# A change to a kernel

A Trainium2 kernel in Tile for eight cores. Each change is traced through the code before it is run; then its result is given, and at the end why.

## The inputs

From the reference program:

~~~python
D_MODEL = 1024
BATCH = 1
SEQ = 512
DEPTH = 2
CONV_CH = 512
N_HEADS = 8
HEAD_DIM = 64
ATTN_CH = N_HEADS * HEAD_DIM
D_MIX = CONV_CH + ATTN_CH
D_IN = 2 * CONV_CH + 3 * ATTN_CH
CONV_K = 31
GRID_W = 64
WIN_R = 8
WIN_C = 16
Q_CB = 16
N_CB = GRID_W // Q_CB
BAND_C = Q_CB + WIN_C
D_FF = 2816
N_EXPERTS = 8
TOP_K = 2
D_FF_EXPERT = 3584
MOE_BLK = 128
N_DENSE = (DEPTH + 1) // 2
N_MOE = DEPTH // 2
D_PLE = 256
LN_EPS = 1e-5
DEEPNORM_ALPHA = (2.0 * DEPTH) ** 0.25
DEEPNORM_BETA = (8.0 * DEPTH) ** -0.25
kernel_name = "hybrid_conformer_natten_moe_deepnorm_encoder"
_drawn_inputs = setup_float32
def setup_float32(seed: int = 0) -> dict:
    key = jax.random.key(0)
    ks = jax.random.split(key, 32)
    f32 = jnp.float32
    nrm = lambda k, shape, s: jax.random.normal(k, shape, f32) * s
    gain = lambda k, shape: 1.0 + 0.02 * jax.random.normal(k, shape, f32)
    return {
        "x": jax.random.normal(ks[0], (BATCH, SEQ, D_MODEL), f32),
        "p": jax.random.normal(ks[1], (DEPTH, BATCH, SEQ, D_PLE), f32),
        "ln_in_g": gain(ks[2], (D_MODEL,)),
        "ln_in_b": nrm(ks[3], (D_MODEL,), 0.02),
        "w_in": nrm(ks[4], (DEPTH, D_MODEL, D_IN), D_MODEL ** -0.5),
        "b_in": nrm(ks[5], (DEPTH, D_IN), 0.02),
        "conv_w": nrm(ks[6], (DEPTH, CONV_K, CONV_CH), CONV_K ** -0.5),
        "conv_b": nrm(ks[7], (DEPTH, CONV_CH), 0.02),
        "conv_ln_g": gain(ks[8], (DEPTH, CONV_CH)),
        "conv_ln_b": nrm(ks[9], (DEPTH, CONV_CH), 0.02),
        "rpb": nrm(ks[10], (DEPTH, N_HEADS, 2 * WIN_R - 1, 2 * WIN_C - 1), 0.02),
        "w_out": nrm(ks[11], (DEPTH, D_MIX, D_MODEL), D_MIX ** -0.5 * DEEPNORM_BETA),
        "b_out": nrm(ks[12], (DEPTH, D_MODEL), 0.02),
        "ln1_g": gain(ks[13], (DEPTH, D_MODEL)),
        "ln1_b": nrm(ks[14], (DEPTH, D_MODEL), 0.02),
        "ffn_w1": nrm(ks[15], (N_DENSE, D_MODEL, D_FF), D_MODEL ** -0.5),
        "ffn_w3": nrm(ks[16], (N_DENSE, D_MODEL, D_FF), D_MODEL ** -0.5),
        "ffn_w2": nrm(ks[17], (N_DENSE, D_FF, D_MODEL), D_FF ** -0.5 * DEEPNORM_BETA),
        "w_router": nrm(ks[18], (N_MOE, D_MODEL, N_EXPERTS), D_MODEL ** -0.5),
        "moe_w1": nrm(ks[19], (N_MOE, N_EXPERTS, D_MODEL, D_FF_EXPERT), D_MODEL ** -0.5),
        "moe_w3": nrm(ks[20], (N_MOE, N_EXPERTS, D_MODEL, D_FF_EXPERT), D_MODEL ** -0.5),
        "moe_w2": nrm(ks[21], (N_MOE, N_EXPERTS, D_FF_EXPERT, D_MODEL), D_FF_EXPERT ** -0.5 * DEEPNORM_BETA),
        "ple_w": nrm(ks[22], (DEPTH, D_PLE, D_MODEL), D_PLE ** -0.5 * DEEPNORM_BETA),
        "ple_gate_w": nrm(ks[23], (DEPTH, D_MODEL, D_MODEL), D_MODEL ** -0.5),
        "ple_gate_b": nrm(ks[24], (DEPTH, D_MODEL), 0.02),
        "ln2_g": gain(ks[25], (DEPTH, D_MODEL)),
        "ln2_b": nrm(ks[26], (DEPTH, D_MODEL), 0.02),
    }
def setup_float32(seed=0):
    import zlib
    import numpy as np
    out = dict(_drawn_inputs(seed))
    spreads = {}
    factors = {'b_in': 6.306,
     'conv_b': 4.451,
     'conv_ln_g': 4.884,
     'conv_ln_b': 6.48,
     'rpb': 52.245,
     'ple_gate_b': 24.908,
     'b_out': 3.021}
    for name, (base, spread) in spreads.items():
        noise = np.random.default_rng([zlib.crc32(name.encode()), seed]).standard_normal(out[name].shape)
        drawn = base * np.exp(spread * noise) if base else spread * noise
        out[name] = __import__('jax').numpy.asarray(drawn.astype(out[name].dtype))
    for name, factor in factors.items():
        out[name] = (out[name] * factor).astype(out[name].dtype)
    return out
def setup_inputs():
    return {k: jnp.asarray(v).astype(jnp.bfloat16) for k, v in setup_float32(0).items()}
~~~

## The kernel

This version passes the check below. Parts that the changes do not touch are left out, as marked.

~~~python
from contextlib import ExitStack
import numpy as np
import ml_dtypes
import concourse.bass as bass
import concourse.tile as tile
from concourse import mybir
from concourse.kernels.custom_comms.mesh import tile_mesh_allgather_device, tile_mesh_alltoall_device
F32 = mybir.dt.float32
BF = mybir.dt.bfloat16
ALU = mybir.AluOpType
ACT = mybir.ActivationFunctionType
AX = mybir.AxisListType
CORES = ("core_a", "core_b", "hbm")
GROUPS = [list(range(8))]
ALPHA = 4.0 ** 0.25
EPS = 1e-5
NEG = -1e30
def input_shard_spec():
    return {
        "x": (None, CORES, None),
                "conv_w": (None, None, CORES),
        "conv_b": (None, CORES),
# ... lines 23 to 33 left out
def _masks():
# ... lines 35 to 37 left out
    for ty in range(3):
        for c_ in range(16):
            c = blk[ty] * 16 + c_
            w0 = min(max(c - 8, 0), 48)
            for kk in range(32):
                kc = band0[ty] + kk
                if not (w0 <= kc < w0 + 16):
                    for r in range(8):
                        m[(7 - r) * 16 + 15 - c_, ty, :, kk] = NEG
    return m.reshape(128, 768).astype(ml_dtypes.bfloat16)
def kernel(tc, ins, outs):
    with ExitStack() as es:
        _Kernel(tc, ins, outs[0], es).run()
def _inline(nc, arr, name, dt=ml_dtypes.bfloat16):
    return nc.inline_tensor(np.ascontiguousarray(arr).astype(dt), name=name)
class _Kernel:
    def __init__(self, tc, ins, out, es):
        self.tc, self.nc, self.ins, self.out, self.es = tc, tc.nc, ins, out, es
        nc = self.nc
        self.V, self.S, self.G, self.PE, self.SY = nc.vector, nc.scalar, nc.gpsimd, nc.tensor, nc.sync
    def pool(self, name, bufs=1, es=None, **kw):
        return (es or self.es).enter_context(self.tc.tile_pool(name=name, bufs=bufs, **kw))
    def ps(self, shape=(128, 512), dt=F32):
        return self.psum.tile(list(shape), dt, tag="ps", name="ps")
    def sync_dep(self, inst, on):
        self.tc.add_manual_dep(inst.ins, on.ins.name, mybir.DependencyInfo(mybir.DependencyClass.Sync, mybir.DependencyReason.DATA), reason="bulk load pacing")
    def bulk(self, dst, src):
        n = 2
        for _, k in dst.ap:
            n *= k
        self.pend.append((dst, src, n / 3.4e5))
    def window(self, anchor, budget):
        first = True
        chain = []
        while self.pend and budget > 0:
            dst, src, us = self.pend.pop(0)
            budget -= us
            d = self.SY.dma_start(dst, src)
            self.sync_dep(d, chain[-3] if len(chain) >= 3 else anchor)
            chain.append(d)
    def allgather(self, dst, src, pat="R p f -> S p R f"):
        tile_mesh_allgather_device(self.tc, dst, src, pat, replica_groups=GROUPS)
    def alltoall(self, dst, src, pat=None, sizes=None):
        tile_mesh_alltoall_device(self.tc, dst, src, pat, sizes, replica_groups=GROUPS)
    def run(self):
        tc, nc, ins, out = self.tc, self.nc, self.ins, self.out
        V, S, G, PE, SY = self.V, self.S, self.G, self.PE, self.SY
        big = self.pool("big")
        self.keep = self.pool("keep")
        self.work = self.pool("work")
        self.work2 = self.pool("work2", 2)
        self.psum = self.pool("psum", 8, space=bass.MemoryType.PSUM)
        dram = self.pool("dram", 1, space=bass.MemoryType.DRAM)
        keep, ps = self.keep, self.ps
        pid = SY.partition_id()
        self.pend = []
        self.w13a = w13a = big.tile([128, 6, 8, 896], BF, name="w13a", tag="a")
        late0 = big.tile([128, 16384], BF, name="late0", tag="late")
# ... lines 96 to 100 left out
        ca = self.pool("ca", es=esA)
        act = self.pool("act", es=esA)
        wa = self.pool("wa", es=esA)
        wa2 = self.pool("wa2", 2, es=esA)
        esL = ExitStack()
        lw = self.pool("lw", es=esL)
        self.wln = self.work
        x_sb = wa.tile([64, 1024], BF, name="x_sb", tag="yn")
        SY.dma_start(x_sb[:], ins["x"][0])
        ident = self.ident = keep.tile([128, 128], BF, name="ident")
        S.dma_start(ident[:], _inline(nc, np.eye(128, dtype=np.float32), "ident_c")[:, :])
        warm = keep.tile([1, 2], F32, name="warm")
        V.memset(warm[:], 1.0)
# ... lines 114 to 116 left out
        def load_rp(l):
            rp = rps[l] = ca.tile([15, 64], BF, name=f"rp{l}")
            V.memset(rp[:], 0.0)
            SY.dma_start(rp[:, 16:47], ins["rpb"][l, 0])
        def store_rp(l):
            rd = rds[l] = dram.tile([15, 64], BF, name=f"rd{l}")
            SY.dma_start(rd[:], rps[l][:])
        load_rp(0)
        pk1 = ca.tile([98, 128], BF, name="pk1")
        for i, nm in enumerate(("ln_in_g", "ln_in_b")):
            SY.dma_start(pk1[8 * i:8 * i + 8, :], ins[nm][:].rearrange("(c p) -> c p", p=128))
        def load_w_in(l, parts, t=None):
            if t is None:
                t = lw.tile([128, 8, 7, 64], BF, name="w_in_sb", tag="w_in")
            src = ins["w_in"][l].rearrange("(k p) (s c) -> p k s c", p=128, s=5)
            for s_, d in parts:
                SY.dma_start(t[:, :, d, :], src[:, :, s_, bass.ds(pid * 64, 64)])
                if d < 4:
                    G.tensor_copy(t[:, :, d + 1, :], t[:, :, d, :])
            return t
        QKV, GA = ((2, 4), (3, 5), (4, 6)), ((1, 2), (0, 0))
        w_in = load_w_in(0, QKV)
        store_rp(0)
        pk2 = ca.tile([44, 128], BF, name="pk2")
        pk3 = ca.tile([64, 128], BF, name="pk3")
# ... lines 142 to 147 left out
        masks = ca.tile([128, 768], BF, name="masks")
        SY.dma_start(masks[:], _inline(nc, _masks(), "mask_c")[:, :])
        rev = ca.tile([128, 128], BF, name="rev")
        SY.dma_start(rev[:], _inline(nc, np.eye(128)[::-1], "rev_c")[:, :])
        bias8, bts = [], []
        def load_bias(l):
            bt = ca.tile([128, 3, 8, 32], BF, name=f"bt{l}", tag="bt")
            rap = rds[l][:]
            ed = dram.tile([3, 16, 480], BF, name=f"ed{l}")
            for ty, b in enumerate((0, -8, -16)):
                SY.dma_start(ed[ty].rearrange("c (i k) -> c i k", k=32), bass.AP(rap.tensor, rap.offset + 16 + b, [[1, 16], [64, 15], [1, 32]]))
            eap = ed[:]
            for ty in range(3):
                SY.dma_start(bt[:, ty].rearrange("p i k -> p (i k)"), bass.AP(eap.tensor, eap.offset + ty * 7680, [[32, 8], [480, 16], [1, 256]]))
            bts.append(bt)
        def combine_bias(l):
            bt = bts[l]
            b8 = ca.tile([128, 768], BF, name=f"b8{l}")
            V.scalar_tensor_tensor(b8[:], bt[:].rearrange("p a b c -> p (a b c)"), 8.0, masks[:], op0=ALU.mult, op1=ALU.add)
            bias8.append(b8)
# ... lines 168 to 174 left out
        def load_rest():
            for nm, o in offs.items():
                SY.dma_start(pk1[o:o + 16, :], ins[nm].rearrange("l (c p) -> (l c) p", p=128))
            SY.dma_start(pk1[96:98, :], ins["ple_gate_b"][:, :])
            SY.dma_start(wr_b[:], ins["w_router"][0].rearrange("(k p) e -> p k e", p=128))
            SY.dma_start(self.mcst[:], _inline(nc, np.triu(np.ones((64, 64)), 1), "tri_c")[:, :])
            SY.dma_start(self.mcf[:], _inline(nc, f, "mcf_c", np.float32)[:, :])
            SY.dma_start(self.slotid[:], _inline(nc, 1024 + np.arange(128)[:, None] + 128 * np.arange(12)[None, :], "slotid_c", np.float32)[:, :])
            load_rp(1)
            store_rp(1)
        def load_wout(l):
            t = lw.tile([128, 8, 1024], BF, name="w_out_sb", tag="w_out")
            for hf in range(2):
                for q in range(2):
                    self.bulk(t[64 * hf:64 * hf + 64, 4 * q:4 * q + 4], ins["w_out"][l, 512 * hf + 256 * q:512 * hf + 256 * q + 256].rearrange("(r p) n -> p r n", p=64))
            return t
        def load_ffn():
            self.bulk(fw1, ins["ffn_w1"][0].rearrange("(k p) f -> p k f", p=128))
            self.bulk(fw3, ins["ffn_w3"][0].rearrange("(k p) f -> p k f", p=128))
            self.bulk(fw2[:, 0:2], ins["ffn_w2"][0, 0:256].rearrange("(k p) n -> p k n", p=128))
            self.bulk(fw2[0:96, 2], ins["ffn_w2"][0, 256:352])
        def load_ple(l):
            gw = wa.tile([128, 8, 128], BF, name="ple_gw", tag="ple_gw")
            self.bulk(gw[:], ins["ple_gate_w"][l].rearrange("(k p) n -> p k n", p=128))
            pw = wa.tile([128, 2, 128], BF, name="ple_w", tag="ple_w")
            self.bulk(pw[:], ins["ple_w"][l].rearrange("(k p) n -> p k n", p=128))
            pr = wa.tile([128, 4, 256], BF, name="p_rows", tag="p_rows")
            self.bulk(pr[:], ins["p"][l, 0].rearrange("(q p) d -> p q d", p=128))
            return gw, pw, pr
        wr_b = ca.tile([128, 8, 8], BF, name="wr_b")
        def load_w13(e, dst, k0, k1):
            for i, nm in enumerate(("moe_w1", "moe_w3")):
                for kk in range(k0, k1, 3):
                    ke = min(kk + 3, k1)
                    self.bulk(dst[:, kk - k0:ke - k0, e, 448 * i:448 * i + 448],
                              ins[nm][0, e, kk * 128:ke * 128].rearrange("(k p) f -> p k f", p=128))
        ones = self.ones = keep.tile([128, 128], BF, name="ones")
        V.memset(ones[:], 1.0 / 1024)
        onesc = ca.tile([64, 64], BF, name="onesc")
        V.memset(onesc[:], 1.0 / 512)
        one1 = keep.tile([64, 64], BF, name="one1")
        V.memset(one1[:], 1.0)
        self.mcst = keep.tile([64, 64], BF, name="mcst")
        f = np.zeros((64, 256), np.float32)
        e8 = np.arange(8)
        f[:, 0:8] = e8 * 128 + 64
        f[:, 8:15] = [1, -1, 1, -1, 1, -1, 1]
        f[:, 16:24] = 1.0
        f[:, 24:40] = np.arange(16) * 128
        f[:, 40:47] = np.arange(1, 8) * 64
        v4 = np.zeros((64, 8, 2, 4), np.float32)
        v4[..., 0] = np.arange(8)[None, :, None] * 64 + np.arange(2)[None, None, :] * 512
        v4[..., 1] = np.arange(64)[:, None, None]
        v4[..., 3] = 1.0
# ... lines 229 to 231 left out
        self.mcf = keep.tile([64, 256], F32, name="mcf")
        self.iota8 = self.mcf[:, 112:120]
        self.iota128 = self.mcf[:, 128:256]
        self.slotid = keep.tile([128, 12], F32, name="slotid")
        xt = ps((128, 512), BF)
        for c in range(8):
            PE.transpose(xt[:, c * 64:(c + 1) * 64], x_sb[:, c * 128:(c + 1) * 128], ident[0:64, 0:64])
        PV = keep.tile([128, 98], F32, name="PV")
        pt0 = ps((128, 16), BF)
        PE.transpose(pt0[:], pk1[0:16, :], ident[0:16, 0:16])
        V.tensor_copy(PV[:, 0:16], pt0[:])
        x0 = self.work.tile([128, 512], F32, name="x0", tag="xres")
# ... lines 244 to 249 left out
        pt2 = ps((128, 44), BF)
        PE.transpose(pt2[:], pk2[:], ident[0:44, 0:44])
        PC = ca.tile([128, 44], F32, name="PC")
        V.tensor_scalar(PC[:, 0:32], pt2[:, 0:32], 0.5, None, op0=ALU.mult)
        V.tensor_copy(PC[:, 32:44], pt2[:, 32:44])
        hbg = ca.tile([128, 2], F32, name="hbg")
        for l in range(2):
            V.tensor_scalar(hbg[:, l:l + 1], PC[:, 33 + 5 * l:34 + 5 * l], 0.5, None, op0=ALU.mult)
        pt3 = ps((128, 64), BF)
        PE.transpose(pt3[:], pk3[:], ident[0:64, 0:64])
        PW = ca.tile([128, 2, 16], F32, name="PW")
        V.tensor_copy(PW[0:64].rearrange("p l j -> p (l j)"), pt3[0:64].rearrange("p (a b) -> p a b", b=2)[:, :, 0])
        V.tensor_copy(PW[64:128].rearrange("p l j -> p (l j)"), pt3[64:128].rearrange("p (a b) -> p a b", b=2)[:, :, 1])
        I2 = keep.tile([128, 64], BF, name="I2")
        V.tensor_tensor(I2[:], ident[:, 0:64], ident[:, 64:128], op=ALU.add)
        diags = []
        for l in range(2):
            d = ca.tile([128, 16, 64], BF, name=f"diag{l}")
            V.tensor_tensor(d[:], I2[:].unsqueeze(1).to_broadcast([128, 16, 64]),
                            PW[:, l, :].unsqueeze(2).to_broadcast([128, 16, 64]), op=ALU.mult)
            diags.append(d)
        c_ = lambda ap: ap.rearrange("p (c t) -> p c t", c=8)
        bt_ = lambda col: col.unsqueeze(2).to_broadcast([128, 8, 64])
        for l in range(2):
            pv = lambda nm: PV[:, offs[nm] + 8 * l:offs[nm] + 8 * l + 8]
            hT = act.tile([128, 8, 8, 64], BF, name="hT", tag="hT")
            self.allgather(hT[:].rearrange("p r k t -> p r (k t)"), hb[:])
            bcol = lambda s_: PC[:, 32 + 5 * l + s_:33 + 5 * l + s_]
            pqk, pvt, pg, pa = ps(), ps((64, 512)), ps(), ps()
            for k in range(8):
# ... lines 280 to 282 left out
            if l == 0:
                load_rest()
                w_out = load_wout(0)
                load_ffn()
                ple = load_ple(0)
                self.window(pa0, 99)
                load_bias(1)
                for e in range(8):
                    load_w13(e, w13a, 0, 6)
            else:
                ple = load_ple(1)
                self.w13b = big.tile([128, 2, 8, 896], BF, name="w13b", tag="late")
                for e in range(8):
                    load_w13(e, self.w13b, 6, 8)
                self.window(pa0, 14)
            qT = act.tile([64, 4, 8, 16], BF, name="qT", tag="qT")
            S.activation(qT[:].rearrange("p j r c -> p r j c"), pqk[0:64, :].rearrange("p (r j c) -> p r j c", r=8, j=4), ACT.Identity, bias=bcol(2)[0:64])
            kT = act.tile([64, 8, 64], BF, name="kT", tag="kT")
# ... lines 301 to 303 left out
            vT = act.tile([64, 8, 8, 16], BF, name="vT", tag="vT")
            pvr = pvt[:].rearrange("p (r c) -> p r c", r=8)
            V.tensor_copy(vT[:, 0:4].rearrange("p j r c -> p r j c"), pvr.rearrange("p r (j c) -> p r j c", j=4))
            S.copy(vT[:, 4:7].rearrange("p j r c -> p r j c"), pvr[:, :, 8:56].rearrange("p r (j c) -> p r j c", j=3))
            pss = []
            for jj in range(2):
# ... lines 310 to 319 left out
            for jj in range(2):
                mx = wa2.tile([128, 2], F32, name="mx")
                V.reduce_max(mx[:], pss[jj][:].rearrange("p (j f) -> p j f", j=2), axis=AX.X)
                V.tensor_scalar(mx[:], mx[:], -0.125, None, op0=ALU.mult)
                pe = wa2.tile([128, 2, 2, 8, 16], BF, name="pe")
                sm = wa2.tile([128, 2], F32, name="sm")
# ... lines 326 to 337 left out
            tg = wa2.tile([128, 512], F32, name="tg", tag="swt")
            S.activation(tg[:], pg[:], ACT.Tanh, bias=hbg[:, l:l + 1], scale=0.5)
            G.tensor_scalar(tg[:], tg[:], 0.5, 0.5, op0=ALU.mult, op1=ALU.add)
            u = act.tile([128, 544], BF, name="u", tag="u")
# ... lines 342 to 345 left out
            for gi in range(7):
                PE.transpose(pvg[:, gi * 64:(gi + 1) * 64], vT[:, gi].rearrange("p r c -> p (r c)"), ident[0:64, 0:64])
            vg = act.tile([128, 7, 64], BF, name="vg", tag="vg")
            V.tensor_copy(vg[:].rearrange("p a b -> p (a b)"), pvg[:])
            mixs = act.tile([128, 8, 64], BF, name="mixs", tag="mixs")
            po = ps((64, 512))
            pTss = []
            for jj in range(2):
                pT = ps((128, 512), BF)
                for j2 in range(2):
                    for hf in range(2):
                        q = 2 * j2 + hf
                        PE.transpose(pT[:, q * 128:(q + 1) * 128], pes[jj][:, j2, hf].rearrange("p i c -> p (i c)"), ident[:])
                pTs = wa2.tile([128, 512], BF, name="pTs")
                V.tensor_copy(pTs[:], pT[:])
# ... lines 361 to 363 left out
                hj = slice(64 * (j % 2), 64 * (j % 2) + 64)
                PE.matmul(py[hj, :], diags[l][:, j], u[:, 2 * j:2 * j + 512], start=(j < 2), stop=(j >= 14), skip_group_check=True)
            cv = wa2.tile([64, 512], F32, name="cv", tag="swt")
            for a in range(2):
                hs = slice(256 * a, 256 * a + 256)
                S.activation(cv[:, hs], py[64:128, hs], ACT.Identity, bias=PC[0:64, 42 + l:43 + l])
                V.tensor_tensor(mixs[0:64].rearrange("p r t -> p (r t)")[:, hs], py[0:64, hs], cv[:, hs], op=ALU.add)
            for j in range(4):
                halves = ((0, 1), (4, 5), (5, 6), (2, 3))[j]
                for hf in range(2):
                    q = 2 * (j % 2) + hf
                    PE.matmul(po[:, j * 128:(j + 1) * 128], vg[:, halves[hf], :], pTss[j // 2][:, q * 128:(q + 1) * 128], start=(hf == 0), stop=(hf == 1))
            S.activation(mixs[64:128].rearrange("p r (j c) -> p j r c", j=4), po[:].rearrange("p (j r c) -> p j r c", j=4, r=8), ACT.Identity, bias=bcol(4)[0:64])
            mixr = act.tile([128, 8, 64], BF, name="mixr", tag="mixr")
            self.alltoall(mixr[:], mixs[:])
            if l == 0:
                w_in = load_w_in(1, QKV + GA)
            ysq = wa.tile([64, 8, 64], BF, name="ysq")
            S.activation(ysq[:], mixr[0:64], ACT.Square)
            st = ps((64, 128))
            for c in range(8):
                an = PE.matmul(st[:, 0:64], onesc[:], mixr[0:64, c, :], start=(c == 0), stop=(c == 7))
            self.window(an, 12 if l == 0 else 99)
            for c in range(8):
                PE.matmul(st[:, 64:128], onesc[:], ysq[:, c, :], start=(c == 0), stop=(c == 7))
            rstd = self.rstd(st, 64)
            bc = lambda m: m.unsqueeze(1).to_broadcast([64, 4, 64])
            yn = wa.tile([64, 8, 64], F32, name="yn", tag="yn")
            th = wa2.tile([64, 8, 64], F32, name="th", tag="swt")
            mixc = act.tile([128, 8, 64], BF, name="mixc", tag="mixc")
            G.tensor_copy(mixc[64:128], mixr[64:128])
            pm = ps()
            for a in range(2):
                cs = slice(4 * a, 4 * a + 4)
                cb = lambda o: PC[0:64, o + 4 * a:o + 4 * a + 4].unsqueeze(2).to_broadcast([64, 4, 64])
                V.tensor_tensor(yn[:, cs], mixr[0:64, cs], bc(st[:, 0:64]), op=ALU.subtract)
                V.tensor_tensor(yn[:, cs], yn[:, cs], bc(rstd[:]), op=ALU.mult)
                V.tensor_tensor(yn[:, cs], yn[:, cs], cb(8 * l), op=ALU.mult)
                V.tensor_tensor(yn[:, cs], yn[:, cs], cb(16 + 8 * l), op=ALU.add)
                S.activation(th[:, cs], yn[:, cs], ACT.Tanh)
                V.scalar_tensor_tensor(mixc[0:64, cs], th[:, cs], 1.0, yn[:, cs], op0=ALU.add, op1=ALU.mult)
            if l == 0:
                pt1 = ps((128, 98), BF)
                PE.transpose(pt1[:], pk1[:], ident[0:98, 0:98])
                V.tensor_copy(PV[:, 16:98], pt1[:, 16:98])
                V.tensor_scalar(PV[:, 96:98], PV[:, 96:98], 0.5, None, op0=ALU.mult)
            resid = wa.tile([128, 512], F32, name="resid")
            G.tensor_scalar(resid[:], hb[:], ALPHA, None, op0=ALU.mult)
            G.tensor_tensor(c_(resid[:]), c_(resid[:]), bt_(pv("b_out")), op=ALU.add)
            for m in range(8):
                for r in range(8):
                    PE.matmul(pm[:, m * 64:(m + 1) * 64], w_out[:, r, m * 128:(m + 1) * 128], mixc[:, r, :], start=(r == 0), stop=(r == 7))
            x1 = self.work.tile([128, 512], F32, name="x1", tag="xres")
            for a in range(2):
                hs = slice(a * 256, a * 256 + 256)
                V.tensor_tensor(x1[:, hs], pm[:, hs], resid[:, hs], op=ALU.add)
            h1b = self.layernorm(x1, pv("ln1_g"), pv("ln1_b"), want32=(l == 1))
            resid2 = self.work.tile([128, 512], F32, name="resid2")
            gw, pw, prow = ple
            pT2 = act.tile([128, 2, 512], BF, name="pT2", tag="vT")
            ptp = ps((128, 1024), BF)
            for k in range(2):
                for q in range(4):
                    PE.transpose(ptp[:, k * 512 + q * 128:k * 512 + (q + 1) * 128], prow[:, q, k * 128:(k + 1) * 128], ident[:])
            S.copy(pT2[:].rearrange("p a b -> p (a b)"), ptp[:])
            pple = ps()
            for k in range(2):
                PE.matmul(pple[:], pw[:, k], pT2[:, k], start=(k == 0), stop=(k == 1))
            if l == 1:
                esL.close()
                wr = ca.tile([128, 8, 8], F32, name="wr")
                G.tensor_copy(wr[:], wr_b[:])
                recv = self.route(self.h32, h1b, wr)
                slots = self.slots(recv, one1)
            h1T = act.tile([128, 8, 8, 64], BF, name="h1T", tag="hT")
            self.allgather(h1T[:].rearrange("p r k t -> p r (k t)"), h1b[:])
            G.tensor_scalar(resid2[:], h1b[:], ALPHA, None, op0=ALU.mult)
            if l == 0:
                w_out = load_wout(1)
                self.pend = self.pend[-4:] + self.pend[:-4]
                z = late0[:, 12800:14336].rearrange("p (a t) -> p a t", a=3)
                mt = ((0, 128), (128, 128), (256, 96))
                for i, (m0, n) in enumerate(mt):
                    pu, pv3 = ps(), ps()
                    for k in range(8):
                        an = PE.matmul(pu[0:n], fw1[:, k, m0:m0 + n], h1T[:, :, k, :], start=(k == 0), stop=(k == 7))
                    if i == 0:
                        self.window(an, 17)
                    for k in range(8):
                        PE.matmul(pv3[0:n], fw3[:, k, m0:m0 + n], h1T[:, :, k, :], start=(k == 0), stop=(k == 7))
                    t = wa2.tile([128, 512], F32, name="swt")
                    S.activation(t[0:n], pu[0:n], ACT.Tanh, scale=0.5)
                    V.scalar_tensor_tensor(t[0:n], t[0:n], 1.0, pu[0:n], op0=ALU.add, op1=ALU.mult)
                    V.scalar_tensor_tensor(z[0:n, i], t[0:n], 0.5, pv3[0:n], op0=ALU.mult, op1=ALU.mult)
            pgate = ps()
            for k in range(8):
                PE.matmul(pgate[:], gw[:, k], h1T[:, :, k, :], start=(k == 0), stop=(k == 7))
            gsb = wa2.tile([128, 512], F32, name="gsb", tag="swt")
            S.activation(gsb[:], pgate[:], ACT.Tanh, bias=PV[:, 96 + l:97 + l], scale=0.5)
            V.scalar_tensor_tensor(gsb[:], gsb[:], 1.0, pple[:], op0=ALU.add, op1=ALU.mult)
            es_ = act.tile([128, 8, 64], BF, name="es_", tag="u")
            G.tensor_scalar(es_[:].rearrange("p s t -> p (s t)"), gsb[:], 0.5, None, op0=ALU.mult)
            er = act.tile([128, 8, 64], BF, name="er", tag="qT")
            if l == 0:
                for m in range(8):
                    pf = ps()
                    for i, (m0, n) in enumerate(mt):
                        PE.matmul(pf[:], fw2[0:n, i, m * 128:(m + 1) * 128], z[0:n, i], start=(i == 0), stop=(i == 2))
                    dst = fs[:, m // 4, :, (m % 4) * 64:(m % 4) * 64 + 64]
                    if m % 2:
                        S.copy(dst, pf[:].rearrange("p (s t) -> p s t", s=8))
                    else:
                        V.tensor_copy(dst, pf[:].rearrange("p (s t) -> p s t", s=8))
                    if m == 1:
                        self.alltoall(er[:], es_[:])
                    if m == 3:
                        self.alltoall_f(act, fs, 0)
                    if m == 7:
                        self.alltoall_f(act, fs, 1)
                G.tensor_tensor(resid2[:], resid2[:], er[:].rearrange("p s t -> p (s t)"), op=ALU.add)
                psf = ps()
                for a in range(2):
                    for r in range(8):
                        an = PE.matmul(psf[:, a * 256:a * 256 + 256], ident[:], self.fr[:, a, r], start=(r == 0), stop=(r == 7))
                self.window(an, 4)
                combine_bias(1)
# ... lines 490 to 494 left out
            x2 = self.work.tile([128, 512], F32, name="x2", tag="xres")
# ... lines 496 to 499 left out
        oall = big.tile([64, 2, 8, 512], BF, name="oall", tag="late")
        orow = self.work.tile([64, 2, 512], BF, name="orow", tag="lnt")
        for a in range(2):
            pot = ps((64, 512), BF)
            for c in range(4):
                PE.transpose(pot[:, c * 128:(c + 1) * 128], hb[:, (4 * a + c) * 64:(4 * a + c + 1) * 64], ident[:])
            if a:
                V.tensor_copy(orow[:, a], pot[:])
            else:
                S.copy(orow[:, a], pot[:])
            self.allgather(oall[:, a], orow[:, a])
            SY.dma_start(out[0, :, 512 * a:512 * a + 512].rearrange("(r t) d -> t r d", t=64), oall[:, a])
    def alltoall_f(self, act, fs, a):
        if a == 0:
            self.fr = act.tile([128, 2, 8, 256], BF, name="fr", tag="hT")
        self.alltoall(self.fr[:, a], fs[:, a])
    def rows(self, hb, name):
        pot = self.ps((64, 1024), BF)
        for c in range(8):
            self.PE.transpose(pot[:, c * 128:(c + 1) * 128], hb[:, c * 64:(c + 1) * 64], self.ident[:])
        t = self.work.tile([64, 1024], BF, name=name, tag="lnt")
        self.S.copy(t[:, 0:512], pot[:, 0:512])
        self.V.tensor_copy(t[:, 512:1024], pot[:, 512:1024])
        return t
    def rstd(self, st, n):
        V = self.V
        I32 = mybir.dt.int32
        w = self.work2.tile([128, 192], F32, name="rstd")
        v, y, q = (w[0:n, 64 * i:64 * i + 64] for i in range(3))
        self.S.activation(q, st[:, 0:64], ACT.Square)
        V.tensor_tensor(v, st[:, 64:128], q, op=ALU.subtract)
        V.tensor_scalar(v, v, 0.0, EPS, op0=ALU.max, op1=ALU.add)
        V.tensor_scalar(y.bitcast(I32), v.bitcast(I32), -0.5, float(0x5f3759df), op0=ALU.mult, op1=ALU.add)
        for _ in range(2):
            V.tensor_tensor(q, y, y, op=ALU.mult)
            V.scalar_tensor_tensor(q, q, -0.5, v, op0=ALU.mult, op1=ALU.mult)
            V.scalar_tensor_tensor(y, q, 1.5, y, op0=ALU.add, op1=ALU.mult)
        return y
    def layernorm(self, x, gcol, bcol, want32=False):
        V, S, G, PE = self.V, self.S, self.G, self.PE
        c_ = lambda ap: ap.rearrange("p (c t) -> p c t", c=8)
        xs = self.work.tile([128, 8, 2, 64], BF, name="xs")
        xc = c_(x[:])
        st = self.ps((128, 128))
        for a in range(2):
            cs = slice(4 * a, 4 * a + 4)
            V.tensor_copy(xs[:, cs, 0, :], xc[:, cs])
            S.activation(xs[:, cs, 1, :], xc[:, cs], ACT.Square)
        for c in range(8):
            PE.matmul(st[:], self.ones[:], xs[:, c].rearrange("p a t -> p (a t)"), start=(c == 0), stop=(c == 7))
        t = self.work.tile([128, 512], F32, name="lnt")
        hb = self.work2.tile([128, 512], BF, name="hb", tag="hb")
        tcv, hbc = c_(t[:]), c_(hb[:])
        if want32:
            self.h32 = self.work.tile([128, 512], F32, name="h32")
        bc = lambda m: m.unsqueeze(1).to_broadcast([128, 4, 64])
        for a in range(2):
            cs = slice(4 * a, 4 * a + 4)
            bt_ = lambda col: col[:, cs].unsqueeze(2).to_broadcast([128, 4, 64])
            V.tensor_tensor(tcv[:, cs], xc[:, cs], bc(st[:, 0:64]), op=ALU.subtract)
            G.tensor_tensor(tcv[:, cs], tcv[:, cs], bt_(gcol), op=ALU.mult)
        rstd = self.rstd(st, 128)
        for a in range(2):
            cs = slice(4 * a, 4 * a + 4)
            bt_ = lambda col: col[:, cs].unsqueeze(2).to_broadcast([128, 4, 64])
            V.tensor_tensor(tcv[:, cs], tcv[:, cs], bc(rstd), op=ALU.mult)
            if want32:
                V.tensor_tensor(c_(self.h32[:])[:, cs], tcv[:, cs], bt_(bcol), op=ALU.add)
                S.copy(hbc[:, cs], c_(self.h32[:])[:, cs])
            else:
                V.tensor_tensor(hbc[:, cs], tcv[:, cs], bt_(bcol), op=ALU.add)
        return hb
    def route(self, h1, h1b, wr):
        V, S, PE, keep, ps = self.V, self.S, self.PE, self.keep, self.ps
        c_ = h1[:].rearrange("p (c t) -> p c t", c=8)
        pr = ps((64, 8))
        for k in range(8):
            PE.matmul(pr[:], c_[:, k, :], wr[:, k, :], start=(k == 0), stop=(k == 7))
        lg = keep.tile([64, 8], F32, name="lg")
        V.tensor_copy(lg[:], pr[:])
        top = keep.tile([64, 8], F32, name="top")
        V.max(out=top[:], in_=lg[:])
        idx = keep.tile([64, 8], mybir.dt.uint32, name="idx")
        V.max_index(idx[:], top[:], lg[:])
        idf = keep.tile([64, 2], F32, name="idf")
        V.tensor_copy(idf[:], idx[:, 0:2])
        send = keep.tile([64, 32], BF, name="rsend")
# ... lines 587 to 589 left out
        d2 = keep.tile([64, 4], F32, name="d2")
        V.tensor_tensor(d2[:, 0:1], top[:, 1:2], top[:, 0:1], op=ALU.subtract)
        S.activation(d2[:, 1:2], d2[:, 0:1], ACT.Exp)
        V.tensor_scalar(d2[:, 2:3], d2[:, 1:2], 1.0, None, op0=ALU.add)
# ... lines 594 to 596 left out
        recv = keep.tile([64, 8, 32], BF, name="rrecv")
        self.allgather(recv[:], send[:])
        hrow = self.rows(h1b, "hrow")
        self.h1d = self.nc.dram_tensor("h1_rows", [512, 1024], BF)
        self.allgather(self.h1d[:, :], hrow[:], "R t d -> S (R t) d")
        return recv
    def slots(self, recv, one1):
        V, G, PE, keep, ps = self.V, self.G, self.PE, self.keep, self.ps
        NB = 12
        I32 = mybir.dt.int32
        esS = ExitStack()
        B = self.pool("moeS", 1, es=esS, reuse_waits="tile")
        cst = self.mcst
        M = B.tile([64, 8, 8], BF, name="M")
# ... lines 611 to 616 left out
        for r in range(7):
            PE.matmul(prk[:, 8 * (r + 1):64], one1[:], M[:, r, :].unsqueeze(1).to_broadcast([64, 7 - r, 8]), start=False, stop=(r == 6), skip_group_check=True)
        cf = self.mcf
        ebase = cf[:, 0:8]
        thr = cf[:, 40:47]
        b7 = lambda ap: ap.unsqueeze(2).to_broadcast([64, 8, 7])
        T = {nm: B.tile([64, 8], F32, name=nm) for nm in ("hn", "od", "p2", "coi", "cpi", "co", "cp", "g8", "w8", "fx")}
        gt, gs, g7, q7 = (B.tile([64, 8, 7], F32, name=nm) for nm in ("gt", "gs", "g7", "q7"))
        V.tensor_tensor(gt[:], b7(ptot[:]), thr.unsqueeze(1).to_broadcast([64, 8, 7]), op=ALU.is_gt)
        V.reduce_sum(T["hn"][:], gt[:], axis=AX.X)
        G.tensor_tensor(gs[:], gt[:], cf[:, 8:15].unsqueeze(1).to_broadcast([64, 8, 7]), op=ALU.mult)
        V.reduce_sum(T["od"][:], gs[:], axis=AX.X)
        hn, od, p2, coi, cpi, co, cp, g8, w8, fx = (T[nm][:] for nm in ("hn", "od", "p2", "coi", "cpi", "co", "cp", "g8", "w8", "fx"))
        V.tensor_tensor(p2, hn, od, op=ALU.subtract)
        V.tensor_tensor_scan(coi, cf[:, 16:24], od, 0.0, op0=ALU.mult, op1=ALU.add)
        V.tensor_tensor_scan(cpi, cf[:, 16:24], p2, 0.0, op0=ALU.mult, op1=ALU.add)
        sc = B.tile([64, 1], F32, name="sc")
        V.tensor_scalar(sc[:], coi[:, 7:8], 128.0, -2112.0, op0=ALU.mult, op1=ALU.add)
        V.tensor_tensor(g8, cpi, hn, op=ALU.subtract)
        V.tensor_tensor(co, coi, od, op=ALU.subtract)
        V.scalar_tensor_tensor(g7[:], b7(g8), 64.0, thr.unsqueeze(1).to_broadcast([64, 8, 7]), op0=ALU.mult, op1=ALU.add)
        V.tensor_scalar(w8, g8, 64.0, 960.0, op0=ALU.mult, op1=ALU.add)
        V.tensor_scalar(fx, co, 128.0, -64.0, op0=ALU.mult, op1=ALU.add)
        V.tensor_scalar(q7[:], g7[:], sc[:], None, op0=ALU.add)
        V.scalar_tensor_tensor(q7[:], g7[:], 576.0, q7[:], op0=ALU.is_ge, op1=ALU.mult)
        TT = B.tile([64, 8, 8], F32, name="TT")
        V.tensor_copy(TT[:, :, 0], cf[:, 0:8])
        V.tensor_tensor(TT[:, :, 1:8], q7[:], b7(w8), op=ALU.add)
        V.tensor_tensor(fx, fx, TT[:, :, 1], op=ALU.subtract)
        V.tensor_tensor(fx, fx, od, op=ALU.mult)
        V.tensor_tensor(TT[:, :, 1], TT[:, :, 1], fx, op=ALU.add)
        V.tensor_tensor(g7[:], TT[:, :, 1:8], TT[:, :, 0:7], op=ALU.subtract)
        ge7 = B.tile([64, 64, 7], F32, name="ge7")
        V.tensor_tensor(ge7[:], prk[:].unsqueeze(2).to_broadcast([64, 64, 7]), thr.unsqueeze(1).to_broadcast([64, 64, 7]), op=ALU.is_ge)
        gd = ge7[:].rearrange("p (r e) j -> p r (e j)", r=8)
        V.tensor_tensor(gd, gd, g7[:].rearrange("p e j -> p (e j)").unsqueeze(1).to_broadcast([64, 8, 56]), op=ALU.mult)
        sl = B.tile([64, 8, 8], F32, name="sl")
        V.reduce_sum(sl[:].rearrange("p r e -> p (r e)"), ge7[:], axis=AX.X)
        V.tensor_tensor(sl[:], sl[:], prk[:].rearrange("p (r e) -> p r e", r=8), op=ALU.add)
        V.tensor_tensor(sl[:], sl[:], cf[:, 0:8].unsqueeze(1).to_broadcast([64, 8, 8]), op=ALU.add)
        tm = B.tile([64, 8, 2, 8], F32, name="tm")
        V.tensor_tensor(tm[:], recv[:, :, 0:16].rearrange("p r (j e) -> p r j e", j=2),
                        sl[:].unsqueeze(2).to_broadcast([64, 8, 2, 8]), op=ALU.mult)
        slot = B.tile([64, 16], F32, name="slot")
        V.reduce_sum(slot[:], tm[:].rearrange("p r j e -> p (r j) e"), axis=AX.X)
        ge = B.tile([64, 16, NB + 1], F32, name="ge")
        V.tensor_tensor(ge[:], slot[:].unsqueeze(2).to_broadcast([64, 16, NB + 1]),
                        cf[:, 24:25 + NB].unsqueeze(1).to_broadcast([64, 16, NB + 1]), op=ALU.is_ge)
        sb = B.tile([64, 16], F32, name="sb")
        V.reduce_sum(sb[:], ge[:, :, 1:NB], axis=AX.X)
        V.scalar_tensor_tensor(sb[:], sb[:], -128.0, slot[:], op0=ALU.mult, op1=ALU.add)
        As = []
        iob = B.tile([64, 128], BF, name="iob")
        G.tensor_copy(iob[:], self.iota128)
        for q in range(2):
            A = B.tile([64, 8, 128], BF, name=f"A{q}")
# ... lines 673 to 675 left out
        oh = B.tile([64, 16, NB], F32, name="oh")
        V.tensor_tensor(oh[:], ge[:, :, 0:NB], ge[:, :, 1:NB + 1], op=ALU.subtract)
        val = B.tile([64, 16, 4], F32, name="val")
        V.tensor_copy(val[:], cf[:, 48:112].rearrange("p (a b) -> p a b", b=4))
        V.tensor_copy(val[:, :, 2], recv[:, :, 16:18])
        Bt = B.tile([64, 16, NB, 4], BF, name="Bt")
        for q, eng in enumerate((V, G)):
            qs = slice(8 * q, 8 * q + 8)
            eng.tensor_tensor(Bt[:, qs], oh[:, qs].unsqueeze(3).to_broadcast([64, 8, NB, 4]),
                              val[:, qs].unsqueeze(2).to_broadcast([64, 8, NB, 4]), op=ALU.mult)
        pl = ps((128, NB * 4))
        for i in range(16):
            PE.matmul(pl[:], As[i // 8][:, i % 8, :], Bt[:, i].rearrange("p b c -> p (b c)"), start=(i == 0), stop=(i == 15))
        L = keep.tile([128, NB, 4], F32, name="L")
        V.tensor_copy(L[:].rearrange("p b c -> p (b c)"), pl[:])
        dest = B.tile([128, NB], F32, name="dest")
        V.tensor_tensor(dest[:], L[:, :, 0], L[:, :, 1], op=ALU.add)
        tk = B.tile([128, NB], F32, name="tk")
        V.tensor_scalar(tk[:], dest[:], 512.0, -512.0, op0=ALU.is_ge, op1=ALU.mult)
        V.tensor_tensor(tk[:], tk[:], dest[:], op=ALU.add)
        tki = keep.tile([128, NB], I32, name="tki")
        V.tensor_copy(tki[:], tk[:])
        inv = B.tile([128, NB], F32, name="inv")
# ... lines 699 to 701 left out
        dsi = keep.tile([128, NB], I32, name="dsi")
        V.tensor_copy(dsi[:], dest[:])
        NX = 12
        xe = B.tile([1, NX, 8], F32, name="xe")
        xef = B.tile([1, NX + 8], F32, name="xef")
        hx = xef[:, NX:NX + 8]
        io = self.iota128[0:1, 0:8].unsqueeze(2).to_broadcast([1, 8, 8])
        V.tensor_tensor(xe[:, 0:8], io, coi[0:1, :].unsqueeze(1).to_broadcast([1, 8, 8]), op=ALU.is_ge)
        V.reduce_sum(xef[:, 0:8], xe[:, 0:8], axis=AX.X)
        key = B.tile([1, 8], F32, name="key")
        G.tensor_scalar(key[:], cpi[0:1, :], -8.0, coi[0:1, 7:8], op0=ALU.add, op1=ALU.add)
        V.tensor_tensor(xe[:, 0:8], io, key[:].unsqueeze(1).to_broadcast([1, 8, 8]), op=ALU.is_ge)
        V.reduce_sum(hx, xe[:, 0:8], axis=AX.X)
        G.tensor_scalar(hx, hx, -8.0, None, op0=ALU.add)
        V.scalar_tensor_tensor(hx, xef[:, 0:8], 8.0, hx, op0=ALU.is_ge, op1=ALU.mult)
        G.tensor_tensor(xef[:, 0:8], xef[:, 0:8], hx, op=ALU.add)
        G.tensor_scalar(key[:], cpi[0:1, :], 0.5, None, op0=ALU.mult)
        V.tensor_tensor(xe[:, 8:12], self.iota128[0:1, 0:4].unsqueeze(2).to_broadcast([1, 4, 8]),
                        key[:].unsqueeze(1).to_broadcast([1, 4, 8]), op=ALU.is_ge)
        V.reduce_sum(xef[:, 8:12], xe[:, 8:12], axis=AX.X)
        G.tensor_scalar(xef[:, 0:NX], xef[:, 0:NX], 7.0, None, op0=ALU.min)
        xei = keep.tile([1, NX], I32, name="xei")
        G.tensor_copy(xei[:], xef[:, 0:NX])
        ex = [PE.value_load(xei[0:1, i:i + 1], min_val=0, max_val=7) for i in range(2)]
        esS.close()
        return L, tki, dsi, ex, xei
    def moe(self, big, slots, I2):
        tc, nc, V, S, G, PE, SY, keep, ps = self.tc, self.nc, self.V, self.S, self.G, self.PE, self.SY, self.keep, self.ps
        NB = 12
        L, tki, dsi, ex, xei = slots
        B = self.pool("moeB", 1, reuse_waits="tile")
# ... lines 733 to 736 left out
        w2 = [B.tile([112, 8, 4, 512], BF, name="w2h0"), None]
        def load_w2(hf):
            for e in range(8):
                self.bulk(w2[hf][:, e], self.ins["moe_w2"][0, e, :, hf * 512:hf * 512 + 512].rearrange("(i p) n -> p i n", p=112))
        def parts(b):
            if b < 8:
                return (slice(0, 64), bass.ds(ex[b], 1)), (slice(64, 128), bass.ds(b, 1))
            return ((slice(0, 128), bass.ds(ex[b], 1)),)
        zT = B.tile([112, NB, 4, 128], BF, name="zT")
        def gather(b):
            xg = B3.tile([128, 1024], BF, name="xg")
            g = G.indirect_dma_start(out=xg[:], out_offset=None, in_=self.h1d[:, :],
                                     in_offset=bass.IndirectOffsetOnAxis(ap=tki[:, b:b + 1], axis=0))
            pxt = ps((128, 1024), BF)
            for k in range(8):
                PE.transpose(pxt[:, k * 128:(k + 1) * 128], xg[:, k * 128:(k + 1) * 128], self.ident[:])
            xT = B2.tile([128, 8, 128], BF, name="xT")
            S.copy(xT[:].rearrange("p a b -> p (a b)"), pxt[:])
            return xT, g
        def gate_up(b, xT):
            pu, pv = ps((128, 448)), ps((128, 448))
# ... lines 758 to 762 left out
            t = B2.tile([128, 448], F32, name="mt")
            S.activation(t[:], pu[:], ACT.Tanh, scale=0.5)
            V.scalar_tensor_tensor(t[:], t[:], 1.0, pu[:], op0=ALU.add, op1=ALU.mult)
            z = B2.tile([128, 448], BF, name="mz")
            V.scalar_tensor_tensor(z[:], t[:], 0.5, pv[:], op0=ALU.mult, op1=ALU.mult)
            return z
        def z_tr(b, z):
            pz = ps((112, 512), BF)
            for i in range(4):
                an = PE.transpose(pz[:, i * 128:(i + 1) * 128], z[:, i * 112:(i + 1) * 112], self.ident[:])
            V.tensor_copy(zT[:, b].rearrange("p a b -> p (a b)"), pz[:])
            return an
        xT, g0 = gather(0)
        load_w2(0)
# ... lines 777 to 787 left out
        w2[1] = big.tile([112, 8, 4, 512], BF, name="w2h1", tag="late")
        load_w2(1)
        self.window(z14, 99)
        yr = big.tile([128, 2, 8, 512], BF, name="yr", tag="a")
        for hf in range(2):
            scat = []
            Yd = nc.dram_tensor(f"y_rows{hf}", [1024 + 128 * NB, 512], BF)
            for b in range(NB):
# ... lines 796 to 799 left out
                ys = B8.tile([128, 512], BF, name="ys")
# ... lines 801 to 811 left out
        for m in range(8):
            for r in range(8):
                PE.matmul(psf[:, m * 64:(m + 1) * 64], yr[:, m // 4, r, (m % 4) * 128:(m % 4 + 1) * 128], I2[:], start=(r == 0), stop=(r == 7))
        return psf
~~~

## The check

Each version is built for the chip and then run in the instruction-level simulator with its race detector on. The run must end, and the outputs must be finite and agree with the reference within bounds. A version can fail by a data race, a semaphore race, a deadlock, NaN or inf, wrong values, a read of memory that it has not written, or a refusal by the build. The simulator fills memory that was never written with NaN and refuses most reads of bytes that still belong to an earlier tile. Tile gives a tile its slot at its first write; tiles of one tag take their slots in the order in which the code first writes them, while other ready work may be reordered; a deadlock over slots is found when the kernel is built.

## Change 1, to the kernel above

~~~diff
--- before.py
+++ after.py
@@ -378,6 +378,18 @@
             self.alltoall(mixr[:], mixs[:])
             if l == 0:
                 w_in = load_w_in(1, QKV + GA)
+            gw, pw, prow = ple
+            pT2 = act.tile([128, 2, 512], BF, name="pT2", tag="vT")
+            ptp = ps((128, 1024), BF)
+            for k in range(2):
+                for q in range(4):
+                    PE.transpose(ptp[:, k * 512 + q * 128:k * 512 + (q + 1) * 128], prow[:, q, k * 128:(k + 1) * 128], ident[:])
+            S.copy(pT2[:].rearrange("p a b -> p (a b)"), ptp[:])
+            pple = ps()
+            for k in range(2):
+                PE.matmul(pple[:], pw[:, k], pT2[:, k], start=(k == 0), stop=(k == 1))
+            plesb = wa.tile([128, 512], F32, name="plesb")
+            S.copy(plesb[:], pple[:])
             ysq = wa.tile([64, 8, 64], BF, name="ysq")
             S.activation(ysq[:], mixr[0:64], ACT.Square)
             st = ps((64, 128))
@@ -419,16 +431,6 @@
                 V.tensor_tensor(x1[:, hs], pm[:, hs], resid[:, hs], op=ALU.add)
             h1b = self.layernorm(x1, pv("ln1_g"), pv("ln1_b"), want32=(l == 1))
             resid2 = self.work.tile([128, 512], F32, name="resid2")
-            gw, pw, prow = ple
-            pT2 = act.tile([128, 2, 512], BF, name="pT2", tag="vT")
-            ptp = ps((128, 1024), BF)
-            for k in range(2):
-                for q in range(4):
-                    PE.transpose(ptp[:, k * 512 + q * 128:k * 512 + (q + 1) * 128], prow[:, q, k * 128:(k + 1) * 128], ident[:])
-            S.copy(pT2[:].rearrange("p a b -> p (a b)"), ptp[:])
-            pple = ps()
-            for k in range(2):
-                PE.matmul(pple[:], pw[:, k], pT2[:, k], start=(k == 0), stop=(k == 1))
             if l == 1:
                 esL.close()
                 wr = ca.tile([128, 8, 8], F32, name="wr")
@@ -460,7 +462,7 @@
                 PE.matmul(pgate[:], gw[:, k], h1T[:, :, k, :], start=(k == 0), stop=(k == 7))
             gsb = wa2.tile([128, 512], F32, name="gsb", tag="swt")
             S.activation(gsb[:], pgate[:], ACT.Tanh, bias=PV[:, 96 + l:97 + l], scale=0.5)
-            V.scalar_tensor_tensor(gsb[:], gsb[:], 1.0, pple[:], op0=ALU.add, op1=ALU.mult)
+            V.scalar_tensor_tensor(gsb[:], gsb[:], 1.0, plesb[:], op0=ALU.add, op1=ALU.mult)
             es_ = act.tile([128, 8, 64], BF, name="es_", tag="u")
             G.tensor_scalar(es_[:].rearrange("p s t -> p (s t)"), gsb[:], 0.5, None, op0=ALU.mult)
             er = act.tile([128, 8, 64], BF, name="er", tag="qT")
@@ -522,19 +524,12 @@
         self.V.tensor_copy(t[:, 512:1024], pot[:, 512:1024])
         return t
     def rstd(self, st, n):
-        V = self.V
-        I32 = mybir.dt.int32
-        w = self.work2.tile([128, 192], F32, name="rstd")
-        v, y, q = (w[0:n, 64 * i:64 * i + 64] for i in range(3))
+        w = self.work2.tile([128, 128], F32, name="rstd")
+        v, q = w[0:n, 0:64], w[0:n, 64:128]
         self.S.activation(q, st[:, 0:64], ACT.Square)
-        V.tensor_tensor(v, st[:, 64:128], q, op=ALU.subtract)
-        V.tensor_scalar(v, v, 0.0, EPS, op0=ALU.max, op1=ALU.add)
-        V.tensor_scalar(y.bitcast(I32), v.bitcast(I32), -0.5, float(0x5f3759df), op0=ALU.mult, op1=ALU.add)
-        for _ in range(2):
-            V.tensor_tensor(q, y, y, op=ALU.mult)
-            V.scalar_tensor_tensor(q, q, -0.5, v, op0=ALU.mult, op1=ALU.mult)
-            V.scalar_tensor_tensor(y, q, 1.5, y, op0=ALU.add, op1=ALU.mult)
-        return y
+        self.V.scalar_tensor_tensor(v, st[:, 64:128], EPS, q, op0=ALU.add, op1=ALU.subtract)
+        self.G.tensor_scalar(v, v, EPS, -0.5, op0=ALU.max, op1=ALU.pow)
+        return v
     def layernorm(self, x, gcol, bcol, want32=False):
         V, S, G, PE = self.V, self.S, self.G, self.PE
         c_ = lambda ap: ap.rearrange("p (c t) -> p c t", c=8)
@@ -553,12 +548,11 @@
         if want32:
             self.h32 = self.work.tile([128, 512], F32, name="h32")
         bc = lambda m: m.unsqueeze(1).to_broadcast([128, 4, 64])
+        rstd = self.rstd(st, 128)
         for a in range(2):
             cs = slice(4 * a, 4 * a + 4)
-            bt_ = lambda col: col[:, cs].unsqueeze(2).to_broadcast([128, 4, 64])
             V.tensor_tensor(tcv[:, cs], xc[:, cs], bc(st[:, 0:64]), op=ALU.subtract)
-            G.tensor_tensor(tcv[:, cs], tcv[:, cs], bt_(gcol), op=ALU.mult)
-        rstd = self.rstd(st, 128)
+            V.tensor_tensor(tcv[:, cs], tcv[:, cs], gcol[:, cs].unsqueeze(2).to_broadcast([128, 4, 64]), op=ALU.mult)
         for a in range(2):
             cs = slice(4 * a, 4 * a + 4)
             bt_ = lambda col: col[:, cs].unsqueeze(2).to_broadcast([128, 4, 64])
~~~

### Trace

1. The diff, in order.
 - Hunk 1 puts the PLE block (`pT2`, tag "vT"; `ptp` and `pple`, PSUM tag "ps") right after `alltoall(mixr)` and adds `plesb`, [128,512] F32 in `wa`, filled by `S.copy`.
 - Hunk 2 deletes the old block after the first layernorm.
 - Hunk 3 makes the gate product read `plesb` instead of `pple`.
 - Hunk 4 rewrites `rstd`: tile of 128 columns instead of 192, one V instruction, one G instruction with `ALU.pow`, returning `v`.
 - Hunk 5 calls `rstd` earlier in `layernorm` and moves the `gcol` multiply from G to V.

2. Is `prow` written in program order before the new transposes, in layer 0? `load_ple` only appends to `self.pend`; a DMA exists only when `window` pops it. The queue is four `w_out` parts (64·4·1024·2 B, 1.54 us each, 6.2 in all), `fw1` and `fw3` (2.1 each), `fw2` (about 2.1), then `gw` 0.77, `pw` 0.19, `pr` 0.77. That is about 14 us, and `self.window(pa0, 99)` drains it early in the layer. All three are written before the moved reads.

3. Layer 1 is the sharper case: the old reads followed `window(an, 99)`, while the new ones precede it, so only `window(pa0, 14)` can have issued them.
 - Layer 0 then queues 8 experts × 2 matrices × 2 pieces = 32 `w13a` pieces, each 128·3·448·2 = 344064 B, 1.01 us.
 - `window(an, 12)` leaves 0.87 after 11 pieces and pops the 12th: 20 remain.
 - `load_wout(1)` appends four, and `self.pend[-4:] + self.pend[:-4]` moves them to the front. `window(an, 17)` spends 6.17 on them; 10.83 remains, and 11 pieces go: 9 remain.
 - `window(an, 4)` pops 4: 5 remain.
 - Layer 1 appends the three `ple` loads, then 16 `w13b` pieces. `window(pa0, 14)` pops the 5 (5.06), then `gw`, `pw`, `pr` (1.73): 6.79 spent, below 14.

 Thus `pr` is the eighth DMA of that window and precedes the transposes in the code. Lines 490 to 494 are unseen; the count rests on the printed calls.

4. Can those loads form a cycle? Each DMA depends on `pa0` or on `chain[-3]`. The `ple` tags have one slot each; layer 1 writes `gw` after layer 0's `pgate`, and `pw`, `prow` after layer 0's moved block. Those readers are all earlier. The `w13b` pieces that wait for "late" come behind `pr` on the queue, so they do not hold it. No edge returns from the PLE block to its own loads.

5. Tag "vT": the order of first writes is `vT`(0), `pT2`(0), `vT`(1), `pT2`(1), as before. `vT` is last read by the `pvg` transposes, before `po` and before the exchange; `pT2`(0) is last read by the `pple` matmuls. Each new writer waits only for earlier readers. Both occupy 2048 B per partition.

6. PSUM slots: `ptp` is 1024 × 2 B, one bank. The score tiles, `pT`, `py` and `po` are consumed by instructions written before the block. `pple` is one accumulation group over a whole bank, k = 0 with `start`, k = 1 with `stop`; `S.copy` then frees it. Formerly it stayed live up to the gate, through routing in layer 1. The number of simultaneously live banks falls at every later point, and `st` follows in tag order with all its inputs independent of any later tile.

7. `plesb`: it has its own default tag and one slot. S writes all [128,512] before `V.scalar_tensor_tensor(gsb[:], gsb[:], 1.0, plesb[:], ...)`. Layer 1's copy waits for layer 0's product, long past. Both V inputs now lie in SBUF at partition 0, so the quadrant warning on two SBUF inputs in the Trainium skill's page "VectorE: DVE Perf Modes" does not apply. `ple` is still unpacked into `gw` ahead of `pgate`.

8. Space: does the growth fit? `plesb` adds 2048 B; `rstd` gives back 2 × 256 = 512 B; net 1536 B. Estimate in bytes while `lw` is open: `big` 86016 + 32768; `work` about 10240; `work2` 3584 before; `keep` about 3600; `ca` about 12300; `act` about 17900; `wa` about 9700; `wa2` about 8300; `lw` 7168 + 16384. That is about 208000 before and 209500 after, against about 208 KiB. Close to the limit, and tiles in the omitted lines are not counted, so an exact sum cannot be formed; the printed ones fit.

9. `rstd` operands. `st[:, 64:128]` is the only PSUM input of the V instruction; `q` is SBUF, so the rule of one PSUM tensor input holds. S reads `st` first, and V waits for `q` anyway. `self.G.tensor_scalar(v, v, ...)` touches SBUF only, as the skill's "PSUM — Partial Sum Buffer" page requires of GpSimd. Whether GpSimd takes `pow`: the Trainium skill does not say; `tensor_scalar` itself is used there in passing code, so this remains a build risk.

10. `rstd` values: the old form gives max(E2 − m², 0) + EPS; the new one max(E2 + EPS − m², EPS), algebraically equal. The base is at least 1e-5, so the power is finite, at most about 316. The old bit-trick with two Newton steps approximated the same number; the new result differs by a few parts per million. For n = 64, `w[0:64]` matches `st` of 64 rows and `mixr[0:64]`. `v` and `q` are columns 0:64 and 64:128 of a 128-column tile, disjoint. The result is still an AP, so both `bc(rstd[:])` and `bc(rstd)` work.

11. `layernorm`: `rstd` needs only `st`, complete before it. First loop: `tcv = (x − mean)·gcol`, now both on V; the second loop multiplies by `rstd` and adds `bcol`, with its own `bt_` still defined there. The removed `bt_` has no remaining user in the first loop. Half a = 0 covers columns 0 to 255, a = 1 the rest. The G-to-V handover on `tcv` disappears; the new one, G's `v` to V, is on tracked tiles, so Tile places the wait.

12. Weighing: the riskiest new access is layer 1's earlier read of `prow`, closed by `self.window(pa0, 14)` with 6.79 us spent when `pr` is popped. Residual risks are a refused `pow` on GpSimd and the unseen part of the space sum. No race, stale read or cycle follows from the printed lines; the forecast is a pass.

Verdict before the run: it passes the check (chance of passing: 77 in 100).

### Result

The version was refused by the build.

~~~text
AssertionError: tensor_scalar on nc.gpsimd: op0=max and op1=pow must each be one of bypass, add, subtract, mult, max, min, is_equal, is_gt, is_ge, is_le, is_lt, the Pool engine's TENSOR_SCALAR op set (neuron-cc: NCC_IXCG966 "Instruction engine check failed (Pool)"; a bit-vector op pair is a Vector-engine-only form there, NCC_IBIR766). not_equal and the bit-vector ops run on nc.vector.tensor_scalar; divide, pow, mod and abs_max on neither engine's tensor_scalar
~~~

## Trying a fix

Step 9 already left this as a build risk: `self.G.tensor_scalar(v, v, EPS, -0.5, op0=ALU.max, op1=ALU.pow)` carries the op1=pow the message refuses; op0=max is allowed. Neither engine's `tensor_scalar` takes pow; the repair here uses another inverse root. No other printed line uses pow.

~~~diff
--- before.py
+++ after.py
@@ -529,6 +529,13 @@
         self.S.activation(q, st[:, 0:64], ACT.Square)
         self.V.scalar_tensor_tensor(v, st[:, 64:128], EPS, q, op0=ALU.add, op1=ALU.subtract)
-        self.G.tensor_scalar(v, v, EPS, -0.5, op0=ALU.max, op1=ALU.pow)
-        return v
+        self.G.tensor_scalar(v, v, EPS, None, op0=ALU.max)
+        V, I32 = self.V, mybir.dt.int32
+        y, q = q, st[:, 64:128]
+        V.tensor_scalar(y.bitcast(I32), v.bitcast(I32), -0.5, float(0x5f3759df), op0=ALU.mult, op1=ALU.add)
+        for _ in range(2):
+            V.tensor_tensor(q, y, y, op=ALU.mult)
+            V.scalar_tensor_tensor(q, q, -0.5, v, op0=ALU.mult, op1=ALU.mult)
+            V.scalar_tensor_tensor(y, q, 1.5, y, op0=ALU.add, op1=ALU.mult)
+        return y
     def layernorm(self, x, gcol, bcol, want32=False):
         V, S, G, PE = self.V, self.S, self.G, self.PE
~~~

Pool keeps only max; Vector runs the passing kernel's seed and two Newton steps. The squared mean's columns become `y`, and the spent `st[:, 64:128]` serves as F32 scratch, so `rstd` stays at 128 columns. Each Vector instruction has at most one PSUM input, and the mean in `st[:, 0:64]` survives. The new risk is the PSUM scratch write; the larger one is the space total with `plesb`, which left-out tiles could push over. Chance of passing: 82 in 100.

The patched version passed the check.

The pass confirms that the refusal is gone and that the left-out tiles, at which the forecast guessed for space, still fit; the patched version was not run on a chip. The patch cures the fault. It gives up the short inverse root, since the seed and two Newton steps return on Vector, and keeps the rest of the change. A third group of 64 columns in `w` could hold the scratch instead of PSUM, for 512 B more over the two slots of `work2`; whether that still fits beside `plesb` was not tried.

## Why change 1 failed

The rule that decides the case comes from the message: an op has to be legal for the engine and the instruction form together, and a power is outside the set for `tensor_scalar` on GpSimd and on Vector alike, so moving the line to V would not have helped. Before the change, `rstd` was protected by building the inverse root from `ALU.mult` and `ALU.add` on Vector, after the integer seed.

On a chip. The build refuses this version, so no program exists and nothing reaches a chip.

The trace in hindsight. Step 9 met the deciding line and left it as "a build risk"; step 12 then named a pass with that question still open. That `tensor_scalar` passes on GpSimd was taken as weak support for a new op in it. The printed Pool `tensor_scalar` calls use only mult, add and min, and the removed `rstd` reached the inverse root by `float(0x5f3759df)` and two Newton rounds. Neither states the rule, but both showed that `pow` had no precedent in the printed kernel.

Step 12 also called the `prow` read the riskiest new access, and rightly took it as closed by the count in step 3. Step 6 overstated one harmless point: the number of live banks falls only from the old place of the block to the gate product, and at the other points after the copy it is unchanged. The sum in step 8 was an estimate. The patched version keeps the moved PLE block, `plesb` and the 128-column tile, and it passed with them. It does not test the difference that step 10 expected from `pow`, since it computes the root by the old steps.

To carry over. When a change puts a new ALU op into an instruction on a given engine, check that op for that engine and that instruction form; other ops passing in the same form do not show it is legal.
